# A change to a kernel

A Trainium2 kernel in Tile for eight cores. Each change is traced through the code before it is run; then its result is given, and at the end why.

## The inputs

From the reference program:

~~~python
D_MODEL = 1024
BATCH = 1
SEQ = 1024
DEPTH = 1
N_META = 16
CHUNK = 128
META_PAD = (-N_META) % CHUNK
RET_HEADS = 8
RET_DK = 64
RET_DV = 128
RET_QK_W = RET_HEADS * RET_DK
RET_V_W = RET_HEADS * RET_DV
MLA_HEADS = 8
MLA_Q_RANK = 384
MLA_KV_RANK = 256
MLA_NOPE = 64
MLA_ROPE = 32
MLA_DV = 64
MLA_QK = MLA_NOPE + MLA_ROPE
D_FF = ((-(-8 * D_MODEL // 3) + 255) // 256) * 256
ROPE_BASE = 10000.0
RMS_EPS = 1e-6
GN_EPS = 1e-5
SPLIT_SIZES = (RET_QK_W, RET_QK_W, RET_V_W, RET_V_W, MLA_Q_RANK, MLA_KV_RANK, MLA_ROPE, D_MODEL, D_MODEL)
SPLIT_IDX = tuple(int(s) for s in np.cumsum(SPLIT_SIZES)[:-1])
D_IN = int(sum(SPLIT_SIZES))
kernel_name = "hybrid_retention_mla_gated_encoder"
_drawn_inputs = setup_float32
def setup_float32(seed: int = 0) -> dict:
    key = jax.random.key(0)
    ks = jax.random.split(key, 24)
    f32 = jnp.float32
    def nrm(k, shape, fan_in):
        return jax.random.normal(k, shape, f32) * (fan_in ** -0.5)
    def gain(k, shape):
        return 1.0 + 0.02 * jax.random.normal(k, shape, f32)
    h_idx = jnp.arange(RET_HEADS, dtype=f32)
    gamma = 1.0 - 2.0 ** (-5.0 - h_idx)
    decay_base = jnp.log(-jnp.log(gamma))
    return {
        'x': jax.random.normal(ks[0], (BATCH, SEQ, D_MODEL), f32),
        'meta_tokens': jax.random.normal(ks[1], (N_META, D_MODEL), f32),
        'norm_mix_w': gain(ks[2], (DEPTH, D_MODEL)),
        'w_in': nrm(ks[3], (DEPTH, D_MODEL, D_IN), D_MODEL),
        'ret_decay_fwd': decay_base[None] + 0.05 * jax.random.normal(ks[4], (DEPTH, RET_HEADS), f32),
        'ret_decay_bwd': decay_base[None] + 0.05 * jax.random.normal(ks[5], (DEPTH, RET_HEADS), f32),
        'ret_gn_w': gain(ks[6], (DEPTH, RET_V_W)),
        'w_ret_out': nrm(ks[7], (DEPTH, RET_V_W, D_MODEL), RET_V_W),
        'mla_q_norm_w': gain(ks[8], (DEPTH, MLA_Q_RANK)),
        'w_uq': nrm(ks[9], (DEPTH, MLA_Q_RANK, MLA_HEADS * MLA_QK), MLA_Q_RANK),
        'mla_kv_norm_w': gain(ks[10], (DEPTH, MLA_KV_RANK)),
        'w_uk': nrm(ks[11], (DEPTH, MLA_KV_RANK, MLA_HEADS * MLA_NOPE), MLA_KV_RANK),
        'w_uv': nrm(ks[12], (DEPTH, MLA_KV_RANK, MLA_HEADS * MLA_DV), MLA_KV_RANK),
        'w_mla_out': nrm(ks[13], (DEPTH, MLA_HEADS * MLA_DV, D_MODEL), MLA_HEADS * MLA_DV),
        'w_o': nrm(ks[14], (DEPTH, D_MODEL, D_MODEL), D_MODEL),
        'norm_ffn_w': gain(ks[15], (DEPTH, D_MODEL)),
        'w_ffn_gate': nrm(ks[16], (DEPTH, D_MODEL, D_FF), D_MODEL),
        'w_ffn_up': nrm(ks[17], (DEPTH, D_MODEL, D_FF), D_MODEL),
        'w_ffn_down': nrm(ks[18], (DEPTH, D_FF, D_MODEL), D_FF),
        'norm_final_w': gain(ks[19], (D_MODEL,)),
    }
def setup_float32(seed=0):
    import zlib
    import numpy as np
    out = dict(_drawn_inputs(seed))
    spreads = {}
    factors = {'norm_mix_w': 3.718,
     'ret_gn_w': 7.971,
     'mla_q_norm_w': 8.0,
     'mla_kv_norm_w': 8.0,
     'norm_ffn_w': 12.805,
     'norm_final_w': 8.057}
    for name, (base, spread) in spreads.items():
        noise = np.random.default_rng([zlib.crc32(name.encode()), seed]).standard_normal(out[name].shape)
        drawn = base * np.exp(spread * noise) if base else spread * noise
        out[name] = __import__('jax').numpy.asarray(drawn.astype(out[name].dtype))
    for name, factor in factors.items():
        out[name] = (out[name] * factor).astype(out[name].dtype)
    return out
def setup_inputs():
    return {k: jnp.asarray(v).astype(jnp.bfloat16) for k, v in setup_float32(0).items()}
~~~

## The kernel

This version passes the check below.

~~~python
from contextlib import ExitStack
import numpy as np
import concourse.bass as bass
from concourse import mybir
F32, BF, FP16 = mybir.dt.float32, mybir.dt.bfloat16, mybir.dt.float16
AF, OP, AX = mybir.ActivationFunctionType, mybir.AluOpType, mybir.AxisListType
GROUP = [list(range(8))]
T, D, FF, NM = 1024, 1024, 2816, 16
SC = 96.0 ** -0.5
def input_shard_spec():
    m = ("core_a", "core_b", "hbm")
    return {
        "x": (None, m, None),
        "w_uq": (None, None, m),
        "w_uk": (None, None, m),
        "w_uv": (None, None, m),
        "ret_decay_fwd": (None, m),
        "ret_decay_bwd": (None, m),
        "ret_gn_w": (None, m),
    }
def rope_table(dim):
    half = dim // 2
    inv = (10000.0 ** (-np.arange(half, dtype=np.float32) / half)).astype(np.float32)
    ang = np.arange(T + NM, dtype=np.float32)[:, None] * inv[None, :]
    c, s = np.cos(ang), np.sin(ang)
    return np.stack([c, c], 1), np.stack([-s, s], 1)
def constants():
    rc, rs = rope_table(64)
    mc, ms = rope_table(32)
    ret = np.concatenate([rc[:, 0], rs.reshape(-1, 64)], 1)
    mla = np.concatenate([mc.reshape(-1, 32), ms.reshape(-1, 32)], 1)
    p = np.arange(128)
    cols = np.stack([127 - p, p, p + 1, 128 - p, np.maximum(15 - p, 0), 0 * p, 0 * p, 0 * p], 1)
    dec = np.concatenate([p[None] - p[:, None], cols], 1)
    cs = (np.concatenate([mla[16:, 0:32].T, mla[16:, 32:64].T], 0) * SC).astype(np.float16)
    rot = ret[16:].reshape(8, 128, 96).transpose(1, 0, 2).reshape(128, 768)
    rot = np.concatenate([rot, dec], 1).astype(np.float16)
    return ret[:16].astype(np.float16), mla.astype(np.float32), cs, rot
def kernel(tc, ins, outs):
    nc = tc.nc
    E = mybir.EngineType
    with (
        tc.sbuf_pool(name="sb", bufs=1) as sb,
        tc.psum_pool(name="ps", bufs=1) as ps,
        tc.manual_schedule(engines={E.PE, E.Activation, E.DVE, E.Pool, E.SP}),
    ):
        body(tc, nc, sb, ps, ins, outs[0])
def body(tc, nc, sb, ps, ins, out):
    ret_np, mla_np, cs_np, rot_np = constants()
    c_ret = nc.inline_tensor(ret_np, name="c_ret")
    c_mla = nc.inline_tensor(mla_np, name="c_mla")
    c_cs = nc.inline_tensor(cs_np, name="c_cs")
    c_rot = nc.inline_tensor(rot_np, name="c_rot")
    c_id16 = nc.inline_tensor(np.eye(128, dtype=np.float16), name="c_id16")
    w_in = ins["w_in"][0].rearrange("(k p) n -> p k n", p=128)
    SYNC = mybir.DependencyInfo(mybir.DependencyClass.Sync, mybir.DependencyReason.DATA)
    flat = lambda ap: ap.rearrange("p t f -> p (t f)")
    v4 = lambda ap: ap.rearrange("p (b t) -> p b t", t=128)
    big = lambda name: ps.tile([128, 2, 512], F32, name=name, tag="big", bufs=2)
    mm = lambda name: ps.tile([128, 512], F32, name=name, tag="mm", bufs=4)
    tr = lambda name: ps.tile([128, 1024], FP16, name=name, tag="mm", bufs=4)
    half = lambda hf: slice(4 * hf, 4 * hf + 4)
    cols = lambda c: slice(512 * c, 512 * c + 512)
    opened, streams = [], []
    def exchange(shared, sems=1):
        if opened:
            opened.pop().__exit__(None, None, None)
        cm = tc.collective(replica_groups=GROUP, shared_outs=shared, sems=sems, stream=len(streams))
        streams.append(cm)
        cc = cm.__enter__()
        opened.append(cm)
        return cc
    bulk = []
    def load(dst, src, bound=True):
        d = nc.sync.dma_start(out=dst, in_=src)
        if len(bulk) >= 3 and bound:
            tc.add_manual_dep(d.ins, bulk[-3].name, SYNC, reason="bounded prefetch")
        bulk.append(d.ins)
        return d
    def behind(d, trig):
        tc.add_manual_dep(d.ins, trig.ins.name, SYNC, reason="behind the exchange")
        return d
    def small(dst, src, eng):
        return eng.dma_start(out=dst, in_=src, allow_slow_non_contiguous=True)
    vec = lambda v, k: v[0].rearrange("(k p) -> p k", p=128)
    x_meta = sb.tile([16, D], BF, name="x_meta", tag="sA")
    nc.gpsimd.dma_start(out=x_meta[:], in_=ins["meta_tokens"][:, :])
    x_own = sb.tile([128, D], BF, name="x_own")
    nc.sync.dma_start(out=x_own[:], in_=ins["x"][0])
    id16 = sb.tile([128, 128], FP16, name="id16")
    nc.sync.dma_start(out=id16[:], in_=c_id16[:, :])
    nwr = sb.tile([8, 2, 128], BF, name="nwr")
    nc.sync.dma_start(out=nwr[:, 0, :], in_=ins["norm_mix_w"][0].rearrange("(k p) -> k p", p=128))
    wh = sb.tile([128, 8, 384], BF, name="wh", tag="wh")
    wc = sb.tile([128, 8, 672], BF, name="wc", tag="W")
    for cs in (slice(384, 672), slice(0, 384)):
        for i in range(2):
            nc.sync.dma_start(out=wc[:, 4 * i:4 * i + 4, cs], in_=w_in[:, 4 * i:4 * i + 4, 3072 + cs.start:3072 + cs.stop])
    ucall = sb.tile([128, 8, D], FP16, name="ucall", tag="U")
    call = sb.tile([128, 8, 768], FP16, name="call", tag="C")
    oall = sb.tile([128, 8, 64], FP16, name="oall")
    yall = sb.tile([128, 8, 128], FP16, name="yall")
    gt = sb.tile([128, 8, 256], FP16, name="gt")
    cc0 = exchange([ucall[:], call[:], oall[:], yall[:], gt[:]], sems=8)
    pid = nc.partition_id()
    mrot_own = sb.tile([128, 64], F32, name="mrot_own")
    small(mrot_own[:], c_mla[bass.ds(pid * 128 + 16, 128), :], nc.gpsimd)
    qkw = sb.tile([128, 6], BF, name="qkw")
    small(qkw[:, 0:3], ins["mla_q_norm_w"][0].rearrange("(p k) -> p k", k=3), nc.sync)
    small(qkw[:, 3:5], ins["mla_kv_norm_w"][0].rearrange("(p k) -> p k", k=2), nc.sync)
    small(qkw[:, 5:6], ins["ret_gn_w"][0].rearrange("(p o) -> p o", o=1), nc.sync)
    wuq = sb.tile([128, 3, 96], BF, name="wuq")
    nc.sync.dma_start(out=wuq[:], in_=ins["w_uq"][0].rearrange("(p k) n -> p k n", k=3))
    wukv = sb.tile([128, 2, 2, 64], BF, name="wukv")
    small(wukv[:, 0], ins["w_uk"][0].rearrange("(p k) n -> p k n", k=2), nc.sync)
    small(wukv[:, 1], ins["w_uv"][0].rearrange("(p k) n -> p k n", k=2), nc.sync)
    def head_weights(parts, ks=slice(0, 8)):
        for off, base, n in parts:
            d = nc.sync.dma_start(out=wh[:, ks, off:off + n], in_=w_in[:, ks, bass.ds(pid * n + base, n)])
        return d
    head_weights(((0, 0, 64), (64, 512, 64)))
    qcs = sb.tile([128, T], FP16, name="qcs")
    nc.sync.dma_start(out=qcs[64:128, :], in_=c_cs[:, :])
    head_weights(((128, 1024, 128),), slice(0, 2))
    nhalf = sb.tile([128, 8], F32, name="nhalf")
    nc.vector.memset(nhalf[:], -0.5)
    eps = sb.tile([128, 1], F32, name="eps")
    nc.vector.memset(eps[:], 1e-6)
    root0 = sb.tile([128, 1], F32, name="root0")
    nc.scalar.activation(root0[:], eps[:], AF.Sqrt)
    ones = sb.tile([128, 128], FP16, name="ones")
    nc.vector.memset(ones[:], 1.0)
    cnat = sb.tile([128, 768], FP16, name="cnat")
    nc.vector.memset(cnat[:, 640:704], 0.0)
    nc.vector.memset(qcs[0:64, :], SC)
    av = sb.tile([128, 9, 65], FP16, name="av")
    nc.vector.memset(av[:, :, 64:65], 1.0)
    ak2 = sb.tile([97, T + NM], FP16, name="ak2")
    nc.gpsimd.memset(ak2[96:97, :], 1.0)
    st = sb.tile([128, 8, 128], F32, name="st", tag="gd")
    nc.vector.memset(st[64:128, 0, :], 0.0)
    cmn = sb.tile([16, 384], FP16, name="cmn")
    nc.vector.memset(cmn[:, 256:320], 0.0)
    def rstd(dst, ms, eps, n=1, p=128):
        tmp = sb.tile([128, 8], F32, name="rtmp", bufs=4)
        nc.vector.tensor_scalar(tmp[:p, :n], ms, 1.0, eps, op0=OP.mult, op1=OP.add)
        return nc.gpsimd.tensor_tensor(dst, tmp[:p, :n], nhalf[:p, :n], op=OP.pow)
    def rsqrt(dst, a, b):
        root = sb.tile([128, 1], F32, name="root", bufs=2)
        nc.scalar.activation(root[:], a, AF.Sqrt, bias=b)
        nc.vector.reciprocal(dst, root[:])
    junk = lambda: sb.tile([128, D], BF, name="junk", bufs=1)
    junkm = sb.tile([16, D], BF, name="junkm", tag="P")
    junkv = lambda: sb.tile([128, 512], BF, name="junkv", bufs=1)
    warm = lambda n: [nc.tensor.matmul(pw[:, 0:128], ones[:], ones[:], start=True, stop=True) for _ in range(n)]
    pw = mm("warm")
    warm(34)
    sso = sb.tile([128, 4], F32, name="sso")
    nc.scalar.activation(junk()[:, 0:512], x_own[:, 0:512], AF.Square, scale=1.0 / 32, accum_out=sso[:, 0:1])
    nc.vector.scalar_tensor_tensor(junkv()[:], x_own[:, 512:1024], 1.0 / D, x_own[:, 512:1024], op0=OP.mult, op1=OP.mult, accum_out=sso[:, 1:2])
    nwf = sb.tile([128, 2, 8], F32, name="nwf")
    r_own = sb.tile([128, 2], F32, name="r_own")
    rt = sb.tile([128, 1], F32, name="rt")
    nc.vector.tensor_scalar(rt[:], sso[:, 1:2], 1e-6, None, op0=OP.add)
    rsqrt(r_own[:, 0:1], sso[:, 0:1], rt[:])
    nc.gpsimd.dma_start(out=nwr[:, 1, :], in_=ins["norm_ffn_w"][0].rearrange("(k p) -> k p", p=128))
    mrotm = sb.tile([16, 64], F32, name="mrotm")
    nc.gpsimd.dma_start(out=mrotm[:], in_=c_mla[0:16, :])
    wfr = sb.tile([1, D], BF, name="wfr")
    nc.gpsimd.dma_start(out=wfr[:], in_=ins["norm_final_w"].rearrange("(o d) -> o d", o=1))
    nc.tensor.matmul(pw[:, 256:264], nwr[:, 0, :], id16[0:8, 0:8], start=True, stop=True)
    nc.vector.tensor_copy(nwf[:, 0, :], pw[:, 256:264])
    dg = sb.tile([128, 128], FP16, name="dg", bufs=2)
    nc.vector.tensor_scalar(dg[:], id16[:], r_own[:, 0:1], None, op0=OP.mult)
    uT = sb.tile([128, 8, 128], FP16, name="uT")
    pto = [mm("pt_own0"), mm("pt_own1")]
    for k in range(8):
        nc.tensor.matmul(pto[k // 4][:, 128 * (k % 4):128 * (k % 4) + 128], x_own[:, 128 * k:128 * k + 128], dg[:], start=True, stop=True)
    nc.vector.tensor_tensor(uT[:, 4:8, :], v4(pto[1][:]), nwf[:, 0, 4:8].unsqueeze(2).to_broadcast((128, 4, 128)), op=OP.mult)
    for k in range(4):
        nc.scalar.activation(uT[:, k, :], pto[0][:, 128 * k:128 * k + 128], AF.Copy, scale=nwf[:, 0, k:k + 1])
    nc.vector.scalar_tensor_tensor(junkm[:], x_meta[:], 1.0 / D, x_meta[:], op0=OP.mult, op1=OP.mult, accum_out=sso[0:16, 3:4])
    rstd(r_own[0:16, 1:2], sso[0:16, 3:4], 1e-6, p=16)
    def rope(dst, src, cos, sin, shape, eng, dt=F32):
        p, n, h = shape
        a, b = (sb.tile([128, 4 if h == 32 else 1, 2, h], dt, name=f"rope_{i}{h}", bufs=3)[:p, :n] for i in "ab")
        eng.tensor_tensor(a, src, cos, op=OP.mult)
        for i in range(2):
            eng.tensor_tensor(b[:, :, i, :], src[:, :, 1 - i, :], sin[:, :, i, :], op=OP.mult)
        eng.tensor_tensor(dst, a, b, op=OP.add)
    h16 = lambda ap: ap.rearrange("p (n a h) -> p n a h", n=1, a=2)
    pck, pcq = mm("pck"), mm("pcq")
    for k in (0, 1, 4, 5, 6, 7, 2, 3):
        nc.tensor.matmul(pck[:, 0:288], uT[:, k, :], wc[:, k, 384:672], start=k == 0, stop=k == 3)
    for k in range(8):
        nc.tensor.matmul(pcq[:, 0:384], uT[:, k, :], wc[:, k, 0:384], start=k == 0, stop=k == 7)
    ss = sb.tile([128, 4], F32, name="ss_c")
    rc = sb.tile([128, 4], F32, name="r_c")
    qkwf = sb.tile([128, 6], F32, name="qkwf")
    pack = sb.tile([128, 768], FP16, name="pack")
    nc.scalar.activation(junk()[:, 0:256], pck[:, 0:256], AF.Square, scale=1.0 / 16, accum_out=ss[:, 1:2])
    rsqrt(rc[:, 1:2], ss[:, 1:2], eps[:])
    pmaj = lambda ap, k: ap.rearrange("p (j k) -> p j k", k=k)
    kmaj = lambda ap, k: ap.rearrange("p (k j) -> p j k", k=k)
    nc.scalar.copy(kmaj(cnat[:, 384:640], 2), pmaj(pck[:, 0:256], 2))
    dgk = sb.tile([128, 128], FP16, name="dg", bufs=2)
    nc.vector.tensor_scalar(dgk[:], id16[:], rc[:, 1:2], None, op0=OP.mult)
    rope(h16(cnat[:, 704:736]), h16(pck[:, 256:288]), h16(mrot_own[:, 0:32]), h16(mrot_own[:, 32:64]), (128, 1, 16), nc.vector)
    warm(4)
    ptk, ptq = mm("pt_ck"), mm("pt_cq")
    for j in range(2):
        nc.tensor.matmul(ptk[:, 128 * j:128 * j + 128], cnat[:, 384 + 128 * j:512 + 128 * j], dgk[:], start=True, stop=True)
    nc.vector.tensor_copy(pack[:, 384:640], ptk[:, 0:256])
    nc.vector.tensor_copy(cnat[:, 736:768], cnat[:, 704:736])
    inc = cc0.remote_dma_broadcast_einops(call[:, :, 384:640], pack[:, 384:640], remote_sem=cc0.sems[0], repeat="R p f -> S p R f")
    nc.scalar.activation(junk()[:, 0:384], pcq[:, 0:384], AF.Square, scale=384.0 ** -0.5, accum_out=ss[:, 0:1])
    rsqrt(rc[:, 0:1], ss[:, 0:1], eps[:])
    nc.scalar.copy(kmaj(cnat[:, 0:384], 3), pmaj(pcq[:, 0:384], 3))
    nc.scalar.activation(ss[:, 3:4], eps[:], AF.Exp)
    dgq = sb.tile([128, 128], FP16, name="dg", bufs=2)
    nc.vector.tensor_scalar(dgq[:], id16[:], rc[:, 0:1], None, op0=OP.mult)
    dgm = sb.tile([16, 16], FP16, name="dgm")
    nc.vector.tensor_scalar(dgm[:], id16[0:16, 0:16], r_own[0:16, 1:2], None, op0=OP.mult)
    warm(14)
    for j in range(3):
        nc.tensor.matmul(ptq[:, 128 * j:128 * j + 128], cnat[:, 128 * j:128 * j + 128], dgq[:], start=True, stop=True)
    ptr = mm("pt_kr")
    nc.tensor.matmul(ptr[:, 0:128], cnat[:, 640:768], id16[:], start=True, stop=True)
    uTm = sb.tile([128, 8, 16], FP16, name="uTm")
    pt = mm("pt_meta")
    for k in range(8):
        nc.tensor.matmul(pt[:, 16 * k:16 * k + 16], x_meta[:, 128 * k:128 * k + 128], dgm[:], start=True, stop=True)
    nc.vector.tensor_copy(pack[:, 0:384], ptq[:, 0:384])
    incq = cc0.remote_dma_broadcast_einops(call[:, :, 0:384], pack[:, 0:384], remote_sem=cc0.sems[4], repeat="R p f -> S p R f")
    nc.vector.tensor_copy(pack[64:128, 640:768], ptr[64:128, 0:128])
    inck = cc0.remote_dma_broadcast_einops(call[64:128, :, 640:768], pack[64:128, 640:768], remote_sem=cc0.sems[7], repeat="R p f -> S p R f")
    warm(8)
    nc.vector.tensor_tensor(uTm[:], pt[:, 0:128].rearrange("p (k t) -> p k t", k=8), nwf[:, 0, :].unsqueeze(2).to_broadcast((128, 8, 16)), op=OP.mult)
    idn = sb.tile([128, 128], FP16, name="idn")
    mid_w = nc.gpsimd.tensor_scalar(idn[:], id16[:], -1.0, None, op0=OP.mult)
    behind(head_weights(((128, 1024, 128),), slice(2, 8)), mid_w)
    gnh = sb.tile([128, 1], F32, name="gnh")
    nc.vector.tensor_copy(qkwf[:], qkw[:])
    nc.gpsimd.tensor_scalar(gnh[:], qkwf[:, 5:6], 0.5, None, op0=OP.mult)
    wuqs = sb.tile([128, 3, 128], FP16, name="wuqs")
    wukvs = sb.tile([128, 2, 128], FP16, name="wukvs")
    for i in range(2):
        nc.vector.tensor_tensor(wukvs[:, :, 64 * i:64 * i + 64], wukv[:, i], qkwf[:, 3:5].unsqueeze(2).to_broadcast((128, 2, 64)), op=OP.mult)
    nc.vector.tensor_tensor(wuqs[:, :, 0:96], wuq[:], qkwf[:, 0:3].unsqueeze(2).to_broadcast((128, 3, 96)), op=OP.mult)
    nc.vector.tensor_copy(wuqs[:, :, 96:112], wuqs[:, :, 80:96])
    nc.vector.tensor_copy(wuqs[:, :, 112:128], wuqs[:, :, 64:80])
    pcm = mm("pcm")
    for k in range(8):
        nc.tensor.matmul(pcm[0:16, 0:288], uTm[:, k, :], wc[:, k, 384:672], start=k == 0, stop=k == 7)
    nc.scalar.activation(junk()[0:16, 0:256], pcm[0:16, 0:256], AF.Square, scale=1.0 / 16, accum_out=ss[0:16, 2:3])
    rstd(rc[0:16, 2:3], ss[0:16, 2:3], 1e-6, p=16)
    sel = sb.tile([128, 96], FP16, name="sel")
    nc.gpsimd.tensor_copy(sel[:], id16[:, 0:96])
    nc.gpsimd.tensor_copy(sel[96:128, 64:96], id16[96:128, 96:128])
    inc0 = [cc0.remote_dma_broadcast_einops(ucall[:, :, cols(a)], flat(uT[:])[:, cols(a)], remote_sem=cc0.sems[(1, 6)[a]], repeat="R p f -> S p R f")
            for a in range(2)]
    cc0.wait_inc(cc0.sems[0], inc, acquire=[call[:, :, 384:640]], expected_ns=3000)
    cc0.wait_inc(cc0.sems[7], inck, acquire=[call[64:128, :, 640:768]], expected_ns=3500)
    cc0.wait_inc(cc0.sems[4], incq, acquire=[call[:, :, 0:384]], expected_ns=5500)
    for a in range(2):
        cc0.wait_inc(cc0.sems[(1, 6)[a]], inc0[a], acquire=[ucall[:, :, cols(a)]], expected_ns=8500 + 2500 * a)
    ifirst = sb.tile([128, 1], F32, name="ifirst")
    first_w = nc.gpsimd.tensor_copy(ifirst[:], eps[:])
    xTo = sb.tile([128, 2, 512], BF, name="xTo")
    wf_bc = sb.tile([128, D], BF, name="wf_bc")
    def spread():
        pwf = big("pwf")
        for a in range(2):
            nc.tensor.matmul(pwf[:, a, :], ones[0:1, :], wfr[0:1, cols(a)], start=True, stop=True)
        nc.scalar.copy(wf_bc[:].rearrange("p (a f) -> p a f", a=2), pwf[:])
    def x_transposed():
        ptw = mm("ptw")
        nc.tensor.matmul(ptw[:, 0:8], nwr[:, 1, :], id16[0:8, 0:8], start=True, stop=True)
        nc.vector.tensor_copy(nwf[:, 1, :], ptw[:, 0:8])
        for a in range(2):
            ptx = mm("ptx")
            for b in range(4):
                k = 4 * a + b
                nc.tensor.matmul(ptx[:, 128 * b:128 * b + 128], x_own[:, 128 * k:128 * k + 128], id16[:], start=True, stop=True)
            nc.scalar.copy(xTo[:, a, :], ptx[:])
    pwarm = big("warm2")
    def warm2(n):
        for _ in range(n):
            nc.tensor.matmul(pwarm[:, 0, 0:128], ones[:], ones[:], start=True, stop=True)
    spread()
    warm2(4)
    behind(head_weights(((256, 2048, 128),)), first_w)
    crotm = sb.tile([16, 96], FP16, name="crotm")
    behind(nc.sync.dma_start(out=crotm[:], in_=c_ret[:, :]), first_w)
    dcy = sb.tile([128, 2], BF, name="dcy")
    for i, key in enumerate(("ret_decay_fwd", "ret_decay_bwd")):
        small(dcy[:, i:i + 1], ins[key][0:1, 0:1].to_broadcast((128, 1)), nc.sync)
    crd = sb.tile([128, 904], FP16, name="crd")
    nc.sync.dma_start(out=crd[:], in_=c_rot[:, :])
    crot = crd[:, 0:768].rearrange("p (t f) -> p t f", t=8)
    cdec = crd[:, 768:904]
    def ring(name, k, n, src, at=None, bound=True):
        at = sb.tile([128, 4096], BF, name=name, tag="ring", bufs=10) if at is None else at
        r = at[:, :k * n].rearrange("p (k n) -> p k n", k=k)
        for h in range(2):
            load(r[:, h * k // 2:(h + 1) * k // 2], src[:, h * k // 2:(h + 1) * k // 2], bound)
        return r
    wg = ring("wg", 8, 256, w_in[:, :, bass.ds(pid * 256 + 3744, 256)])
    wro, wmo, wo = ([ring(f"{key}{i}", 4, D, ins[key][0].rearrange("(k p) n -> p k n", p=128)[:, 4 * i:4 * i + 4, :]) for i in range(n)]
                    for key, n in (("w_ret_out", 2), ("w_mla_out", 1), ("w_o", 2)))
    FCH = [(512 * i, min(512, FF - 512 * i)) for i in range(6)]
    w_gate = ins["w_ffn_gate"][0].rearrange("(k p) n -> p k n", p=128)
    w_up = ins["w_ffn_up"][0].rearrange("(k p) n -> p k n", p=128)
    w_down = ins["w_ffn_down"][0].rearrange("(k p) n -> p k n", p=128)
    prj = sb.tile([128, 9, 256], FP16, name="prj", tag="P")
    def meta_ret():
        pmm = mm("pmm")
        for k in range(8):
            nc.tensor.matmul(pmm[0:16, 0:256], uTm[:, k, :], wh[:, k, 0:256], start=k == 0, stop=k == 7)
        nc.scalar.copy(prj[0:16, 8, 0:256], pmm[0:16, 0:256])
    cmeta = sb.tile([128, 3, 16], FP16, name="cmeta")
    rgt = sb.tile([128, 8, 128], FP16, name="rgt", tag="rgt")
    sg = sb.tile([128, 8, 128], FP16, name="sg", tag="sg")
    qkr = sb.tile([128, 9, 128], FP16, name="qkr")
    qfb = sb.tile([128, 8, 128], FP16, name="qfb", tag="qfb")
    kfb = sb.tile([128, 9, 128], FP16, name="kfb", tag="kfb")
    ed = sb.tile([128, 4], F32, name="ed")
    dm = sb.tile([128, 128], F32, name="dm")
    mask = sb.tile([128, 128], F32, name="mask")
    wv = sb.tile([128, 8], F32, name="wv")
    wks = sb.tile([128, 8], F32, name="wks")
    r4 = lambda ap: ap.rearrange("p t (b h) -> p t b h", b=2)
    def rot(p, t0, n, c, tab, eng):
        ts, cs = slice(t0, t0 + n), slice(c, c + 64)
        rope(r4(qkr[:p, ts, cs]), r4(prj[:p, ts, cs]), tab[:, :, 0:32].unsqueeze(2).to_broadcast((p, n, 2, 32)), r4(tab[:, :, 32:96]), (p, n, 32), eng, FP16)
    def ret_proj(t):
        pm = mm("pm")
        for k in range(8):
            nc.tensor.matmul(pm[:, 0:256], ucall[:, t, 128 * k:128 * k + 128], wh[:, k, 0:256], start=k == 0, stop=k == 7)
        nc.scalar.copy(prj[:, t, :], pm[:, 0:256])
    pms = [None, None]
    def ret_part(i, a):
        if a == 0:
            pms[i] = mm("pms")
        for j in range(2):
            for k in range(4 * a, 4 * a + 4):
                nc.tensor.matmul(pms[i][:, 256 * j:256 * j + 256], ucall[:, 2 * i + j, 128 * k:128 * k + 128], wh[:, k, 0:256], start=j + k == 0, stop=j + k == 8)
        if a:
            nc.scalar.copy(prj[:, 2 * i:2 * i + 2, :], pms[i][:].rearrange("p (t f) -> p t f", t=2))
    phg = [None, None]
    def ret_g(hf, part=None):
        if not part:
            phg[hf] = mm("phg")
        for i in range(4) if part is None else (2 * part, 2 * part + 1):
            for k in range(8):
                nc.tensor.matmul(phg[hf][:, 128 * i:128 * i + 128], ucall[:, 4 * hf + i, 128 * k:128 * k + 128], wh[:, k, 256:384], start=k == 0, stop=k == 7)
        if part != 0:
            nc.scalar.activation(rgt[:, half(hf), :], v4(phg[hf][:]), AF.Tanh, scale=0.5)
    def decays_a():
        nc.scalar.activation(ed[:, 0:2], dcy[:], AF.Exp)
        nc.gpsimd.tensor_copy(ed[0:64, 2:3], ed[0:64, 0:1])
        nc.gpsimd.tensor_copy(ed[64:128, 2:3], ed[64:128, 1:2])
        for c, e in ((0, 0), (1, 1), (2, 0), (3, 1), (4, 0)):
            nc.gpsimd.tensor_scalar(wv[:, c:c + 1], cdec[:, 128 + c:129 + c], ed[:, e:e + 1], None, op0=OP.mult)
        nc.gpsimd.tensor_scalar(wv[:, 5:6], ed[:, 2:3], 128.0, None, op0=OP.mult)
        nc.gpsimd.tensor_scalar(ed[:, 3:4], ed[:, 1:2], -1.0, None, op0=OP.mult)
    def decays_c():
        nc.vector.tensor_scalar(dm[:], cdec[:, 0:128], ed[:, 0:1], None, op0=OP.mult)
        nc.vector.scalar_tensor_tensor(dm[:], cdec[:, 0:128], ed[:, 3:4], dm[:], op0=OP.mult, op1=OP.max)
        nc.scalar.activation(mask[:], dm[:], AF.Exp, scale=-1.0)
    def decays_b():
        nc.scalar.activation(wv[:, 0:6], wv[:, 0:6], AF.Exp, scale=-1.0)
        nc.gpsimd.tensor_scalar(wks[:, 0:5], wv[:, 0:5], 0.125, None, op0=OP.mult)
        rot(16, 8, 1, 64, crotm[:].unsqueeze(1), nc.gpsimd)
        nc.gpsimd.tensor_scalar(kfb[0:16, 8, 0:64], qkr[0:16, 8, 64:128], wks[0:16, 4:5], None, op0=OP.mult)
    def ret_rot(hf):
        hs = half(hf)
        rot(128, 4 * hf, 4, 64, crot[:, hs], nc.vector)
        for i in range(2):
            nc.vector.tensor_scalar(kfb[:, hs, 64 * i:64 * i + 64], qkr[:, hs, 64:128], wks[:, i:i + 1], None, op0=OP.mult)
        rot(128, 4 * hf, 4, 0, crot[:, hs], nc.gpsimd)
    def ret_q(hf):
        hs = half(hf)
        for i in range(2):
            nc.vector.tensor_scalar(qfb[:, hs, 64 * i:64 * i + 64], qkr[:, hs, 0:64], wv[:, 2 + i:3 + i], None, op0=OP.mult)
    def ret_sg(hf):
        hs = half(hf)
        nc.vector.scalar_tensor_tensor(sg[:, hs, :], rgt[:, hs, :], 1.0, v4(phg[hf][:]), op0=OP.add, op1=OP.mult)
    keys = call[:, :, 640:768]
    aq = sb.tile([128, T], FP16, name="aq")
    aq2 = sb.tile([97, T], FP16, name="aq2")
    mx = sb.tile([128, 8], F32, name="mx")
    mxm = sb.tile([128, 8], F32, name="mxm")
    nm = sb.tile([128, 8], FP16, name="nm")
    on = sb.tile([128, 8, 64], FP16, name="on")
    pTT = []
    rs_o = sb.tile([128, 8], F32, name="rs_o")
    def meta_c():
        nc.vector.tensor_scalar(kmaj(cmn[:, 0:256], 2), pmaj(pcm[0:16, 0:256], 2), rc[0:16, 2:3], None, op0=OP.mult)
        rope(h16(cmn[:, 320:352]), h16(pcm[0:16, 256:288]), h16(mrotm[:, 0:32]), h16(mrotm[:, 32:64]), (16, 1, 16), nc.vector)
        nc.vector.tensor_copy(cmn[:, 352:384], cmn[:, 320:352])
    def meta_t():
        pt = tr("pt_cm")
        for j in range(3):
            nc.tensor.transpose(pt[:, 16 * j:16 * j + 16], cmn[:, 128 * j:128 * j + 128], id16[0:16, 0:16])
        nc.vector.tensor_copy(flat(cmeta[:]), pt[:, 0:48])
    def mla_q(hf):
        pq = mm("pq")
        for k in range(3):
            nc.tensor.matmul(pq[:], wuqs[:, k, :], call[:, half(hf), 128 * k:128 * k + 128], start=k == 0, stop=k == 2)
        nc.vector.tensor_tensor(aq[:, cols(hf)], pq[:], qcs[:, cols(hf)], op=OP.mult)
    def mla_k(hf):
        pk = mm("pk")
        for k in range(2):
            nc.tensor.matmul(pk[0:64, :], wukvs[:, k, 0:64], call[:, half(hf), 384 + 128 * k:512 + 128 * k], start=k == 0, stop=k == 1)
        nc.scalar.copy(keys[0:64, half(hf), :], v4(pk[0:64, :]))
    def mla_km():
        pk = mm("pk")
        for k in range(2):
            nc.tensor.matmul(pk[0:64, 0:16], wukvs[:, k, 0:64], cmeta[:, k, :], start=k == 0, stop=k == 1)
        nc.scalar.copy(cmeta[0:64, 2, :], pk[0:64, 0:16])
        pv = mm("pvm")
        for k in range(2):
            nc.tensor.matmul(pv[0:16, 0:64], cmeta[:, k, :], wukvs[:, k, 64:128], start=k == 0, stop=k == 1)
        nc.scalar.copy(av[0:16, 8, 0:64], pv[0:16, 0:64])
    def mla_mm():
        psm = mm("psm")
        for t in range(8):
            nc.tensor.matmul(psm[:, 16 * t:16 * t + 16], aq[:, 128 * t:128 * t + 128], cmeta[:, 2, :], start=True, stop=True)
        nc.vector.reduce_max(out=mxm[:], in_=psm[:, 0:128].rearrange("p (t m) -> p t m", t=8), axis=AX.X)
    def mla_ak2():
        nc.gpsimd.tensor_copy(ak2[0:96, 0:T].rearrange("p (t f) -> p t f", t=8), keys[0:96])
        nc.gpsimd.tensor_copy(ak2[0:96, T:T + NM], cmeta[0:96, 2, :])
    def mla_max(t):
        pS = big("pS")
        for j in range(2):
            nc.tensor.matmul(pS[:, j, :], aq[:, 128 * t:128 * t + 128], keys[:, 4 * j:4 * j + 4, :], start=True, stop=True)
        nc.vector.reduce_max(out=mx[:, t:t + 1], in_=pS[:], axis=AX.XY)
        if t % 4 == 3:
            nc.vector.tensor_tensor(nm[:, half(t // 4)], mx[:, half(t // 4)], mxm[:, half(t // 4)], op=OP.max)
    def mla_sel(hf):
        p2 = mm("p2")
        nc.tensor.matmul(p2[0:96, :], sel[:], aq[:, cols(hf)], start=True, stop=True)
        nc.scalar.copy(aq2[0:96, cols(hf)], p2[0:96, :])
    def mla_row(hf):
        pr = mm("pr")
        for i in range(4):
            t = 4 * hf + i
            nc.tensor.matmul(pr[96:97, 128 * i:128 * i + 128], nm[:, t:t + 1], idn[:], start=True, stop=True)
        nc.vector.tensor_copy(aq2[96:97, cols(hf)], pr[96:97, :])
    def mla_exp(hf, j):
        if j == 0:
            pTT.append(sb.tile([128, 9, 512], FP16, name=f"pT{hf}", tag="W"))
        pS = big("pST")
        for a in range(2):
            kt = 2 * j + a
            nc.tensor.matmul(pS[:, a, :], ak2[0:97, 128 * kt:128 * kt + 128], aq2[:, cols(hf)], start=True, stop=True)
        nc.scalar.activation(pTT[hf][:, 2 * j:2 * j + 2, :], pS[:], AF.Exp)
    def mla_expm(hf):
        pS = mm("pSm")
        nc.tensor.matmul(pS[0:16, :], ak2[0:97, T:T + NM], aq2[:, cols(hf)], start=True, stop=True)
        nc.scalar.activation(pTT[hf][0:16, 8, :], pS[0:16, :], AF.Exp)
    def mla_v():
        pv = mm("pv")
        pvv = pv[:].rearrange("p (t f) -> p t f", t=8)
        for t in range(8):
            for k in range(2):
                nc.tensor.matmul(pvv[:, t, :], call[:, t, 384 + 128 * k:512 + 128 * k], wukvs[:, k, 64:128], start=k == 0, stop=k == 1)
        nc.scalar.copy(av[:, 0:8, 0:64], pvv)
    def mla_pv(hf):
        hs = half(hf)
        po = mm("po")
        pov = po[:, 0:260].rearrange("p (t f) -> p t f", t=4)
        for i in range(4):
            for kt in (8, 0, 1, 2, 3, 4, 5, 6, 7):
                kp = 128 if kt < 8 else 16
                nc.tensor.matmul(pov[:, i, :], pTT[hf][:kp, kt, 128 * i:128 * i + 128], av[:kp, kt, :], start=kt == 8, stop=kt == 7)
        nc.vector.reciprocal(rs_o[:, hs], pov[:, :, 64])
        nc.vector.tensor_tensor(on[:, hs, :], pov[:, :, 0:64], rs_o[:, hs].unsqueeze(2).to_broadcast((128, 4, 64)), op=OP.mult)
    def mla_send():
        inc = cc0.remote_dma_broadcast_einops(oall[:], on[:], remote_sem=cc0.sems[2], rearrange="R p S f -> S p R f")
        cc0.wait_inc(cc0.sems[2], inc, acquire=[oall[:]], expected_ns=2500)
    stb = sb.tile([128, 8, 128], BF, name="stb", tag="sA")
    qT = sb.tile([64, 8, 128], FP16, name="rqT", tag="rqT")
    kT = sb.tile([64, 8, 128], FP16, name="rkT", tag="rkT")
    qfbT = sb.tile([128, 8, 128], FP16, name="qfbT", tag="rqfbT")
    vb = prj[:, :, 128:256]
    smk = sb.tile([128, 8, 128], BF, name="smk")
    yT = sb.tile([128, 8, 128], FP16, name="yT", tag="rkT")
    ygn = sb.tile([128, 8, 128], FP16, name="ygn")
    yg = sb.tile([128, 8, 128], FP16, name="yg", tag="qfb")
    mv = sb.tile([128, 8, 2], F32, name="mv")
    rs_y = sb.tile([128, 8], F32, name="rs_y")
    nb = sb.tile([128, 8], F32, name="nb")
    pys = [None, None]
    def ret_tr(i):
        src, dst, w = ((qkr[:, 0:8, 0:64], qT, 64), (qkr[:, 0:8, 64:128], kT, 64), (qfb, qfbT, 128))[i]
        pt = tr("pt_r") if i else ps.tile([128, 2048], FP16, name="pt_r", tag="big", bufs=2)[:, 0:1024]
        for t in range(8):
            nc.tensor.transpose(pt[0:w, 128 * t:128 * t + 128], src[:, t, :], id16[:])
        if i == 0:
            nc.scalar.activation(flat(dst[:]), pt[0:w, :], AF.Copy, scale=0.125)
        else:
            (nc.scalar.copy if i == 2 else nc.vector.tensor_copy)(flat(dst[:]), pt[0:w, :])
    def ret_state():
        for a in range(2):
            pst = mm("pst")
            pv_ = v4(pst[:])
            for s in range(4 * a, 4 * a + 4):
                if s == 0:
                    nc.tensor.matmul(pv_[0:64, 0, :], kfb[0:16, 8, 0:64], prj[0:16, 8, 128:256], start=True, stop=True)
                    continue
                nc.tensor.matmul(pv_[0:64, s % 4, :], kfb[:, s - 1, 0:64], prj[:, s - 1, 128:256], start=True, stop=True)
                nc.tensor.matmul(pv_[64:128, s % 4, :], kfb[:, 8 - s, 64:128], prj[:, 8 - s, 128:256], start=True, stop=True)
            for s in range(4 * a, 4 * a + 4):
                if s == 0:
                    nc.vector.tensor_copy(st[0:64, 0, :], pv_[0:64, 0, :])
                else:
                    nc.vector.scalar_tensor_tensor(st[:, s, :], st[:, s - 1, :], wv[:, 5:6], pv_[:, s % 4, :], op0=OP.mult, op1=OP.add)
    def ret_stb():
        nc.gpsimd.tensor_copy(stb[0:64], st[0:64])
        nc.scalar.copy(stb[64:128], st[64:128, ::-1, :])
    def ret_score(hf):
        psS = big("psS")[:, 0, :]
        for i in range(4):
            t = 4 * hf + i
            nc.tensor.matmul(psS[:, 128 * i:128 * i + 128], kT[:, t, :], qT[:, t, :], start=True, stop=True)
        nc.vector.tensor_tensor(smk[:, half(hf), :], v4(psS[:]), mask[:].unsqueeze(1).to_broadcast((128, 4, 128)), op=OP.mult)
    def ret_y(hf):
        py = pys[hf] = mm("py")
        for i in range(4):
            t = 4 * hf + i
            o = py[:, 128 * i:128 * i + 128]
            nc.tensor.matmul(o, smk[:, t, :], vb[:, t, :], start=True, stop=False)
            nc.tensor.matmul(o, qfbT[:, t, :], stb[:, t, :], start=False, stop=True)
        st6 = sb.tile([128, 4, 6], F32, name="st6", bufs=2)
        for i in range(4):
            t = 4 * hf + i
            nc.vector.bn_stats(st6[:, i, :], py[:, 128 * i:128 * i + 128])
        for i in range(4):
            nc.vector.bn_aggr(mv[:, 4 * hf + i, :], st6[:, i, :])
        rstd(rs_y[:, half(hf)], mv[:, half(hf), 1], 1e-5, n=4)
    def ret_norm(hf):
        hs = half(hf)
        if hf:
            for i in range(4):
                t = 4 * hf + i
                nc.vector.tensor_scalar(ygn[:, t, :], pys[hf][:, 128 * i:128 * i + 128], mv[:, t, 0:1], rs_y[:, t:t + 1], op0=OP.subtract, op1=OP.mult)
            return
        nc.vector.scalar_tensor_tensor(nb[:, hs], mv[:, hs, 0], -1.0, rs_y[:, hs], op0=OP.mult, op1=OP.mult)
        for i in range(4):
            t = 4 * hf + i
            nc.scalar.activation(ygn[:, t, :], pys[hf][:, 128 * i:128 * i + 128], AF.Identity, scale=rs_y[:, t:t + 1], bias=nb[:, t:t + 1])
    def ret_gate(hf):
        hs = half(hf)
        nc.vector.tensor_tensor(yg[:, hs, :], ygn[:, hs, :], sg[:, hs, :], op=OP.mult)
    def ret_send():
        pt = tr("pt_y")
        for t in range(8):
            nc.tensor.transpose(pt[:, 128 * t:128 * t + 128], yg[:, t, :], id16[:])
        nc.vector.tensor_scalar(flat(yT[:]), pt[:], gnh[:], None, op0=OP.mult)
        inc = cc0.remote_dma_broadcast_einops(yall[:], yT[:], remote_sem=cc0.sems[3], rearrange="R p S f -> S p R f")
        cc0.wait_inc(cc0.sems[3], inc, acquire=[yall[:]], expected_ns=2500)
    pgs = [None] * 4
    gsrc = []
    def gates(c, part=None):
        b, hf = c % 2, c // 2
        if not part:
            pgs[c] = mm("pg")
        if not gsrc:
            gsrc.append(sb.tile([128, 8, 256], FP16, name="gsrc", tag="wh"))
        for k in range(8) if part is None else range(4 * part, 4 * part + 4):
            nc.tensor.matmul(pgs[c][:], wg[:, k, 128 * b:128 * b + 128], ucall[:, half(hf), 128 * k:128 * k + 128], start=k == 0, stop=k == 7)
        if part != 0:
            nc.scalar.activation(gsrc[0][:, half(hf), 128 * b:128 * b + 128], v4(pgs[c][:]), AF.Tanh, scale=0.5)
    def gates_send():
        inc = cc0.remote_dma_broadcast_einops(gt[:], gsrc[0][:], remote_sem=cc0.sems[5], rearrange="R p S f -> S p R f")
        cc0.wait_inc(cc0.sems[5], inc, acquire=[gt[:]], expected_ns=4000)
    def proj(dst, w, src, nk, b0, n):
        for k in range(nk):
            for b in range(n):
                cs = slice(128 * (b0 + b), 128 * (b0 + b) + 128)
                nc.tensor.matmul(dst[:, 128 * b:128 * b + 128], w[k // 4][:, k % 4, cs], src[:, k, :], start=k + b == 0, stop=k + b == nk + n - 2)
    mla_k(0)
    mla_k(1)
    meta_c()
    mla_q(0)
    mla_q(1)
    x_transposed()
    mla_max(0)
    meta_t()
    mla_v()
    mla_max(1)
    mla_km()
    mla_max(2)
    ret_part(0, 0)
    mla_mm()
    mla_sel(0)
    mla_sel(1)
    mla_max(3)
    ret_part(1, 0)
    mla_ak2()
    mla_max(4)
    ret_part(0, 1)
    mla_row(0)
    ret_part(1, 1)
    mla_max(5)
    meta_ret()
    mla_exp(0, 0)
    ret_proj(4)
    mla_max(6)
    decays_a()
    mla_exp(0, 1)
    ret_proj(5)
    mla_max(7)
    decays_b()
    mla_exp(0, 2)
    wgu, wdn = [], []
    def gate_up(c, a, at=None):
        o, n = FCH[c]
        return ring(f"w{'gu'[a]}{c}", 8, n, (w_gate, w_up)[a][:, :, o:o + n], at)
    spare_c = sb.tile([128, 4096], BF, name="spareC", tag="C")
    wgu += [[gate_up(0, 0), gate_up(0, 1)], [gate_up(1, 0), gate_up(1, 1, spare_c[:])], [gate_up(2, 0)]]
    ret_rot(0)
    ret_proj(6)
    mla_exp(0, 3)
    mla_expm(0)
    mla_row(1)
    ret_proj(7)
    decays_c()
    ret_q(0)
    ret_rot(1)
    mla_pv(0)
    ret_state()
    ret_q(1)
    ret_tr(1)
    ret_tr(0)
    mla_exp(1, 0)
    ret_stb()
    ret_g(0, 0)
    ret_g(0, 1)
    ret_tr(2)
    ret_score(0)
    ret_score(1)
    ret_sg(0)
    ret_g(1, 0)
    ret_y(0)
    ret_y(1)
    ret_g(1, 1)
    mla_exp(1, 1)
    ret_norm(0)
    mla_exp(1, 2)
    ret_norm(1)
    ret_sg(1)
    gates(0)
    mla_exp(1, 3)
    ret_gate(0)
    ret_gate(1)
    gates(1, 0)
    ret_send()
    mla_expm(1)
    gates(1, 1)
    gates(2)
    mla_pv(1)
    mla_send()
    gates(3)
    gates_send()
    spare_u = sb.tile([128, 2, 4096], BF, name="spareU", tag="U")
    mark = len(bulk)
    wgu[2].append(gate_up(2, 1, spare_u[:, 0, :]))
    wgu.append([gate_up(3, 0, spare_u[:, 1, :])])
    for d in bulk[mark:mark + 3]:
        tc.add_manual_dep(d, cc0.last_trigger.ins.name, SYNC, reason="behind the exchange")
    wgu[3].append(gate_up(3, 1))
    wgu += [[gate_up(c, a) for a in range(2)] for c in range(4, 6)]
    for o, n, kk in ((0, 384, 8), (384, 256, 16), (640, 384, 8)):
        for k0 in range(0, 22, kk):
            k1 = min(22, k0 + kk)
            wdn.append((o, n, k0, k1, ring(f"wdown{o}_{k0}", k1 - k0, n, w_down[:, k0:k1, o:o + n], bound=False)))
    oT = sb.tile([128, 4, 128], FP16, name="oT")
    mb = sb.tile([128, 8, 128], F32, name="mb", tag="gd")
    mT = sb.tile([128, 8, 128], BF, name="mT", tag="rqT")
    gtv = lambda i, b0, n: gt[:].rearrange("p r (b t) -> p (r b) t", b=2)[:, 8 * i + b0:8 * i + b0 + n, :]
    for b0, n in ((0, 4), (4, 4)):
        pyr = mm("pyr")
        proj(pyr, wro, yall, 8, b0, n)
        if b0 == 0:
            pt = tr("pt_o")
            for k in range(4):
                nc.tensor.transpose(pt[:, 128 * k:128 * k + 128], flat(oall[:, 2 * k:2 * k + 2, :]), id16[:])
            nc.scalar.copy(flat(oT[:]), pt[:, 0:512])
        nc.vector.scalar_tensor_tensor(mb[:, b0:b0 + n, :], gtv(0, b0, n), 1.0, v4(pyr[:, 0:128 * n]), op0=OP.add, op1=OP.mult)
    for b0, n in ((0, 2), (2, 3), (5, 3)):
        pym = mm("pym")
        proj(pym, wmo, oT, 4, b0, n)
        ma = sb.tile([128, 4, 128], F32, name="ma", tag="g1", bufs=2)[:, 0:n, :]
        nc.vector.scalar_tensor_tensor(ma, gtv(1, b0, n), 1.0, v4(pym[:, 0:128 * n]), op0=OP.add, op1=OP.mult)
        nc.vector.tensor_tensor(mT[:, b0:b0 + n, :], ma, mb[:, b0:b0 + n, :], op=OP.add)
    h2T = sb.tile([128, 8, 128], FP16, name="h2T", tag="P")
    u2T = sb.tile([128, 8, 128], BF, name="u2T", tag="sA")
    sqT = sb.tile([128, 8, 128], BF, name="sqT", tag="sg")
    xTv = v4(flat(xTo[:]))
    for b0, n in ((0, 4), (4, 3), (7, 1)):
        ph = mm("ph")
        proj(ph, wo, mT, 8, b0, n)
        bs = slice(b0, b0 + n)
        nc.vector.scalar_tensor_tensor(h2T[:, bs, :], v4(ph[:, 0:128 * n]), 0.5, xTv[:, bs, :], op0=OP.mult, op1=OP.add)
        nc.vector.tensor_tensor(u2T[:, bs, :], h2T[:, bs, :], nwf[:, 1, bs].unsqueeze(2).to_broadcast((128, n, 128)), op=OP.mult)
        nc.scalar.activation(sqT[:, bs, :], h2T[:, bs, :], AF.Square)
    sq = sb.tile([128, 6], F32, name="sq")
    r2 = sb.tile([128, 2], F32, name="r2")
    r2b = sb.tile([128, 128], FP16, name="r2b")
    aT = sb.tile([128, 22, 128], BF, name="aT", tag="W")
    slr = sb.tile([128, 2, 2, 512], BF, name="slr", tag="gd")
    def ffn_half(c, a):
        n = FCH[c][1]
        pg = mm("pgu")
        for k in range(8):
            for b in range(n // 128):
                nc.tensor.matmul(pg[:, 128 * b:128 * b + 128], wgu[c][a][:, k, 128 * b:128 * b + 128], u2T[:, k, :], start=k + b == 0, stop=k + b == 6 + n // 128)
        return pg
    def factor_a():
        pss = big("pss")[:, 0, :]
        for b in range(8):
            nc.tensor.matmul(pss[:, 0:1], sqT[:, b, :], ones[:, 0:1], start=b == 0, stop=b == 7)
        nc.vector.tensor_scalar(sq[:, 5:6], pss[:, 0:1], 1.0 / D, None, op0=OP.mult)
        rstd(r2[:, 0:1], sq[:, 5:6], 1e-6)
        dg2 = sb.tile([128, 128], FP16, name="dg", bufs=2)
        nc.vector.tensor_scalar(dg2[:], id16[:], r2[:, 0:1], None, op0=OP.mult)
        return dg2
    def factor_b(dg2):
        prb = big("prb")[:, 0, :]
        nc.tensor.matmul(prb[:, 0:128], ones[:], dg2[:], start=True, stop=True)
        nc.vector.tensor_copy(r2b[:], prb[:, 0:128])
    for c, (o, n) in enumerate(FCH):
        nb_ = n // 128
        pg = ffn_half(c, 0)
        if c == 0:
            dg2 = factor_a()
        pu = ffn_half(c, 1)
        if c == 0:
            factor_b(dg2)
            yfin = sb.tile([128, 8, D], BF, name="yfin", tag="U")
            rall = sb.tile([128, 8, 1], F32, name="rall")
            cc4 = exchange([yfin[:], rall[:]], sems=6)
        rb = r2b[:].unsqueeze(1).to_broadcast((128, nb_, 128))
        g1 = sb.tile([128, 512], F32, name="g1", bufs=2)
        nc.vector.tensor_tensor(v4(g1[:, 0:n]), v4(pg[:, 0:n]), rb, op=OP.mult)
        sl, sr = (slr[:, i, c % 2, :] for i in range(2))
        nc.scalar.activation(sl[:, 0:n], g1[:, 0:n], AF.Silu)
        nc.vector.tensor_tensor(v4(sr[:, 0:n]), v4(sl[:, 0:n]), rb, op=OP.mult)
        nc.vector.tensor_tensor(flat(aT[:, 4 * c:4 * c + nb_, :]), pu[:, 0:n], sr[:, 0:n], op=OP.mult)
    yo = sb.tile([128, D], BF, name="yo", tag="rqfbT")
    sq3 = sb.tile([128, 8], F32, name="sq3")
    nc.vector.memset(sq3[:, 7:8], 1e-6)
    nc.scalar.activation(sq3[:, 7:8], sq3[:, 7:8], AF.Sqrt)
    for _ in range(2):
        for k in range(7):
            nc.vector.memset(sq3[:, k:k + 1], 1e-6)
    PIECES = [(o, n, mm("pd")[:, 0:n]) for o, n in ((0, 384), (384, 256), (640, 128), (768, 128), (896, 128))]
    for q, (o, n, pq) in enumerate(PIECES):
        cs = slice(o, o + n)
        for k in range(o // 128, (o + n) // 128):
            nc.tensor.matmul(pq[:, 128 * k - o:128 * k - o + 128], h2T[:, k, :], id16[:], start=128 * k == o, stop=False)
        for wo_, wn, k0, k1, w in wdn:
            if wo_ <= o < wo_ + wn:
                for k in range(k0, k1):
                    nc.tensor.matmul(pq, aT[:, k, :], w[:, k - k0, o - wo_:o - wo_ + n], start=False, stop=k == 21)
        nc.vector.tensor_tensor(yo[:, cs], pq, wf_bc[:, cs], op=OP.mult)
        nc.scalar.activation(junk()[:, 0:n], pq, AF.Square, scale=1.0 / 32, accum_out=sq3[:, q + 1:q + 2])
        if q == 3:
            nc.vector.reduce_sum(out=sq3[:, 6:7], in_=sq3[:, 0:5], axis=AX.X)
        inc = cc4.remote_dma_broadcast_einops(yfin[:, :, cs], yo[:, cs], remote_sem=cc4.sems[q], repeat="R p f -> S p R f")
    nc.scalar.activation(r2[:, 0:1], sq3[:, 5:6], AF.Sqrt, bias=sq3[:, 6:7])
    nc.vector.reciprocal(r2[:, 1:2], r2[:, 0:1])
    inc2 = cc4.remote_dma_broadcast_einops(rall[:], r2[:, 1:2], remote_sem=cc4.sems[5], repeat="R p f -> S p R f")
    out_t = out[0].rearrange("(r p) d -> p r d", p=128)
    ys = sb.tile([128, D], BF, name="ys", tag="sA")
    nc.vector.tensor_scalar(ys[:], yo[:], r2[:, 1:2], None, op0=OP.mult)
    nc.sync.dma_start(out=out_t[:, 0, :], in_=ys[:])
    for q, (o, n, pq) in enumerate(PIECES):
        cc4.wait_inc(cc4.sems[q], inc, acquire=[yfin[:, :, o:o + n]], expected_ns=3000)
    cc4.wait_inc(cc4.sems[5], inc2, acquire=[rall[:]], expected_ns=2000)
    opened.pop().__exit__(None, None, None)
    for r in (1, 2, 4, 5, 3, 6, 7):
        if r in (3, 6):
            nc.scalar.activation(yfin[:, r, :], yfin[:, r, :], AF.Copy, scale=rall[:, r, 0:1])
        else:
            nc.vector.tensor_scalar(yfin[:, r, :], yfin[:, r, :], rall[:, r, 0:1], None, op0=OP.mult)
    for lo, hi in ((1, 2), (2, 3), (3, 6), (6, 8)):
        nc.sync.dma_start(out=out_t[:, lo:hi, :], in_=yfin[:, lo:hi, :])
~~~

## The check

Each version is built for the chip and then run in the instruction-level simulator with its race detector on. The run must end, and the outputs must be finite and agree with the reference within bounds. A version can fail by a data race, a semaphore race, a deadlock, NaN or inf, wrong values, a read of memory that it has not written, or a refusal by the build. The simulator fills memory that was never written with NaN and refuses most reads of bytes that still belong to an earlier tile. Tile gives a tile its slot at its first write; tiles of one tag take their slots in the order in which the code first writes them, while other ready work may be reordered; a deadlock over slots is found when the kernel is built.

## Change 1, to the kernel above

~~~diff
--- before.py
+++ after.py
@@ -234,7 +234,14 @@
     incq = cc0.remote_dma_broadcast_einops(call[:, :, 0:384], pack[:, 0:384], remote_sem=cc0.sems[4], repeat="R p f -> S p R f")
     nc.vector.tensor_copy(pack[64:128, 640:768], ptr[64:128, 0:128])
     inck = cc0.remote_dma_broadcast_einops(call[64:128, :, 640:768], pack[64:128, 640:768], remote_sem=cc0.sems[7], repeat="R p f -> S p R f")
-    warm(8)
+    wf_bc = sb.tile([128, D], BF, name="wf_bc")
+    def spread():
+        pwf = big("pwf")
+        for a in range(2):
+            nc.tensor.matmul(pwf[:, a, :], ones[0:1, :], wfr[0:1, cols(a)], start=True, stop=True)
+        nc.scalar.copy(wf_bc[:].rearrange("p (a f) -> p a f", a=2), pwf[:])
+    spread()
+    warm(4)
     nc.vector.tensor_tensor(uTm[:], pt[:, 0:128].rearrange("p (k t) -> p k t", k=8), nwf[:, 0, :].unsqueeze(2).to_broadcast((128, 8, 16)), op=OP.mult)
     idn = sb.tile([128, 128], FP16, name="idn")
     mid_w = nc.gpsimd.tensor_scalar(idn[:], id16[:], -1.0, None, op0=OP.mult)
@@ -267,12 +274,6 @@
     ifirst = sb.tile([128, 1], F32, name="ifirst")
     first_w = nc.gpsimd.tensor_copy(ifirst[:], eps[:])
     xTo = sb.tile([128, 2, 512], BF, name="xTo")
-    wf_bc = sb.tile([128, D], BF, name="wf_bc")
-    def spread():
-        pwf = big("pwf")
-        for a in range(2):
-            nc.tensor.matmul(pwf[:, a, :], ones[0:1, :], wfr[0:1, cols(a)], start=True, stop=True)
-        nc.scalar.copy(wf_bc[:].rearrange("p (a f) -> p a f", a=2), pwf[:])
     def x_transposed():
         ptw = mm("ptw")
         nc.tensor.matmul(ptw[:, 0:8], nwr[:, 1, :], id16[0:8, 0:8], start=True, stop=True)
@@ -283,12 +284,6 @@
                 k = 4 * a + b
                 nc.tensor.matmul(ptx[:, 128 * b:128 * b + 128], x_own[:, 128 * k:128 * k + 128], id16[:], start=True, stop=True)
             nc.scalar.copy(xTo[:, a, :], ptx[:])
-    pwarm = big("warm2")
-    def warm2(n):
-        for _ in range(n):
-            nc.tensor.matmul(pwarm[:, 0, 0:128], ones[:], ones[:], start=True, stop=True)
-    spread()
-    warm2(4)
     behind(head_weights(((256, 2048, 128),)), first_w)
     crotm = sb.tile([16, 96], FP16, name="crotm")
     behind(nc.sync.dma_start(out=crotm[:], in_=c_ret[:, :]), first_w)
@@ -586,25 +581,25 @@
     meta_c()
     mla_q(0)
     mla_q(1)
-    x_transposed()
     mla_max(0)
     meta_t()
     mla_v()
     mla_max(1)
+    mla_max(2)
     mla_km()
-    mla_max(2)
+    x_transposed()
+    mla_max(3)
     ret_part(0, 0)
     mla_mm()
     mla_sel(0)
     mla_sel(1)
-    mla_max(3)
+    mla_max(4)
     ret_part(1, 0)
     mla_ak2()
-    mla_max(4)
+    mla_row(0)
+    mla_max(5)
     ret_part(0, 1)
-    mla_row(0)
     ret_part(1, 1)
-    mla_max(5)
     meta_ret()
     mla_exp(0, 0)
     ret_proj(4)
~~~

### Trace

1. Hunks, in order.
 - Hunk 1: `warm(8)` becomes `wf_bc`, `spread()` and `warm(4)`, placed after the third broadcast of `pack`. It touches tag "big" (`pwf`, 4 KiB, two banks), `wf_bc`, `ones`, `wfr` and `pw`.
 - Hunk 2: the later definitions of `wf_bc` and `spread` go.
 - Hunk 3: `pwarm`, `warm2`, and the calls `spread()` and `warm2(4)` go.
 - Hunk 4: `x_transposed`, `mla_max(2..5)`, `mla_row(0)` and `ret_part(0, 1)` change places. It touches tags "mm" and "big", and `mx`, `mxm`, `nm`, `aq2`, `xTo`.

2. Hunk 1, operands: are the sources of `spread()` written by then? `ones` comes from `nc.vector.memset(ones[:], 1.0)`, and `wfr` from the gpsimd DMA of `norm_final_w`; both stand earlier in the code. `cols` and `big` are defined near the top of `body`. Each matmul fills 512 fp32 columns, which is one bank, with `start=True`. The ScalarE copy reads both halves after they are written. Nothing is missing here.

3. Hunk 1, banks: `pwf` is now the first "big" tile, and "mm" holds the other four banks (4 x 2 KiB). `pw` was already alive up to `warm(8)`, so keeping it up to `warm(4)` leaves `pcm` facing the same slot demand as before: `pw`, `ptq`, `ptr`, `pt`, with `ptq` and `ptr` released by VectorE copies that are issued earlier. No cycle follows.

4. Hunks 2 and 3: does any name survive its removal? `warm2` and `pwarm` occur only in the deleted lines, and `wf_bc` is read later by the `yo` multiplication, still under the name bound in hunk 1. `first_w` remains for `behind(...)`. No wait goes with the deleted matmuls beyond those Tile derives.

5. Hunk 4, `x_transposed`: it reads `nwr`, `x_own`, `id16` and writes `nwf[:, 1, :]` and `xTo`. The first readers of these are in the `h2T` loop, far later. Its three "mm" tiles, `ptw` and two `ptx`, are each evacuated within the function. No "mm" tile is held open across it: `ret_part(0, 0)`, which opens `pms[0]`, comes after. Closed.

6. Hunk 4, `mla_max`, run by hand. `mla_max(0)`, `(1)`, `(2)` do two matmuls into `pS` and `reduce_max` into `mx[:, t:t + 1]`; `keys` and `aq` are ready from `mla_k`, `mla_q` and the `inck` wait. For t = 0, 1, 2 the test `t % 4 == 3` is false. For t = 3 it is true, and the function issues `nc.vector.tensor_tensor(nm[:, half(0)], mx[:, half(0)], mxm[:, half(0)], op=OP.max)`, which reads `mxm[:, 0:4]`.

7. Who writes `mxm`? Question: is there a write before that read? The tile is made by `mxm = sb.tile([128, 8], F32, name="mxm")` with no memset. The only write is in `mla_mm`: `nc.vector.reduce_max(out=mxm[:], ...)`. Old order: `mla_max(2)`, `ret_part(0, 0)`, `mla_mm()`, `mla_sel(0)`, `mla_sel(1)`, `mla_max(3)`, so the write came first. New order: `mla_km()`, `x_transposed()`, `mla_max(3)`, `ret_part(0, 0)`, `mla_mm()`. The read now precedes the only write in the code.

8. Can scheduling repair that? Both instructions are on VectorE, and `E.DVE` is in `manual_schedule`. Dependencies are drawn from access history in code order, so the later `reduce_max` becomes a write after the read, never a producer for it. A tile gets its slot at its first write, so `mxm` has not even been given one at the read. The tag is its own, with one buffer, so no earlier tile supplies valid bytes either. The fault holds on every schedule.

9. Remaining moves. `mla_max(7)` reads `mxm[:, 4:8]` after `mla_mm`, so it is sound. `mla_row(0)` reads `nm[:, 0..3]` after `mla_max(3)`, and `idn` long after its Pool write; its order is right, but the values would be derived from the bad maximum. `mla_ak2` still follows `mla_km`, and `mla_exp(0, 0)` still follows `mla_row(0)` and `mla_sel(0)`. For "mm", `pms[0]` and `pms[1]` are open while `pr` needs a third slot, and four exist. No deadlock.

10. Weighing: the spread move and the transposes close. The certain fault is `mla_max(3)` reading `mxm[:, 0:4]` before `mla_mm` writes it. The read of unwritten bytes is met first, whether at build or in the simulator. The forecast is a failure by a read of memory never written.

Verdict before the run: it reads memory that it has not written, or goes out of bounds (chance of passing: 2 in 100).

### Result

The version read memory that it had not written, or went out of bounds.

~~~text
concourse.bass_interp.WorkerFailure: Worker process crashed during simulation: 1 (exit code 1), 3 (exit code 1), 5 (exit code 1), 6 (exit code 1), 7 (exit code 1)
Worker 1 raised RuntimeError: Attempt to read data for sbuf tensor mxm_425 (id: 92) accessed memory that's uninitialized
(The other workers' errors are in this exception's `raised`, and on stderr.)
~~~

## Trying a fix

Step 7 found this fault: worker 1's uninitialized read of `mxm_425` is the `mxm[:, 0:4]` operand in `mla_max(3)`. The repair must supply `mla_mm()` before it, yet after `mla_km()`, which completes `cmeta`; directly before `mla_max(3)` keeps every other move.

~~~diff
--- before.py
+++ after.py
@@ -589,7 +589,7 @@
     mla_km()
     x_transposed()
+    mla_mm()
     mla_max(3)
     ret_part(0, 0)
-    mla_mm()
     mla_sel(0)
     mla_sel(1)
~~~

`mla_mm()` now fills all eight columns of `mxm` before `nm[:, 0:4]` is formed; its inputs `aq` and `cmeta` are written by then. `psm` is released by its reduction, before `pms[0]` opens. The remaining risk is `mla_row(0)`: `pr` is written while `pms[0]` and `pms[1]` stay open, so it needs a third of four "mm" slots, with both `p2` tiles released by ScalarE copies already issued. No cycle is visible, so a pass is likely. Chance of passing: 93 in 100.

The patched version passed the check.

The run confirms that `mla_mm()` before `mla_max(3)` cures the uninitialized read and that the change's other moves pass together; the patched version was not run on a chip. Of what the change moved, it gives up only the placing of `mla_max(3)` ahead of `mla_mm()`. It also puts `ret_part(0, 0)` after `mla_mm()`, where the kernel before the change and the change both had it ahead. The `nm` maximum for the first half could instead be issued after `mla_mm()` and before `mla_row(0)`; that was not run. No hunk was tested alone.

## Why change 1 failed

Tile takes dependencies from the order in which the code makes the accesses, so a later write never supplies an earlier read. Before the change, `mla_mm()` stood ahead of `mla_max(3)`, and that order alone protected `mxm`, which has no memset.

By the code, a chip would be harmed too, though this is not run: stray bytes could enter the maximum of the first four query tiles, and a large one could drive a row's weights to zero.

The trace in hindsight. The forecast was right. Steps 6 to 8 decided it and hold: the branch at t = 3, the single writer of `mxm`, and its place after the read. Counted again, `mla_max` reads `mxm` only at t = 3 and t = 7. The message settles step 10's doubt whether the read would be met at build or in the simulator: it was met during simulation. The pass of the patched version bears out steps 3, 5 and 9 on the slots and the moved `spread()`, for the build and the simulator, since it keeps those moves.

To carry over. When calls of helper functions are reordered, confirm for each call that whatever it reads is still written earlier in the code. Include the operands that only a conditional branch reads, here `mxm` under `t % 4 == 3`.
